# A change to a kernel

A Trainium2 kernel in Tile. Each change is traced through the code before it is run; then its result is given, and at the end why.

## The inputs

From the reference program:

~~~python
D_MODEL = 1024
BATCH = 1
SEQ = 1024
DEPTH = 1
HEAD_DIM = 64
ATTN_HEADS = 8
ATTN_WIDTH = ATTN_HEADS * HEAD_DIM
ROPE_DIM = HEAD_DIM // 4
ROPE_THETA = 500000.0
DILATED_PATTERNS = ((128, 1), (512, 4), (2048, 16))
HG_HEADS = 4
HG_EXPAND = 128
HG_VDIM = 128
HG_KDIM = HG_HEADS * HG_EXPAND
HG_WIDTH = HG_HEADS * HG_VDIM
HG_CHUNK = 64
MIX_WIDTH = ATTN_WIDTH + HG_WIDTH
IN_SIZES = (ATTN_WIDTH, ATTN_WIDTH, ATTN_WIDTH, HG_KDIM, HG_KDIM, HG_WIDTH, HG_WIDTH)
IN_COLS = sum(IN_SIZES)
D_FF = 2816
EPS = 1e-6
NEG_INF = -1e30
kernel_name = 'hymba_longnet_hgrn2_macaron_block'
_drawn_inputs = setup_inputs
def setup_inputs(seed: int = 0) -> dict:
    key = jax.random.key(seed)
    ks = jax.random.split(key, 20)
    f32 = jnp.float32
    def nrm(k, shape, fan_in):
        return jax.random.normal(k, shape, f32) * (fan_in ** -0.5)
    def gain(k, shape):
        return 1.0 + 0.02 * jax.random.normal(k, shape, f32)
    return {
        'x': jax.random.normal(ks[0], (BATCH, SEQ, D_MODEL), f32),
        'ffn1_norm': gain(ks[1], (DEPTH, D_MODEL)),
        'ffn1_w1': nrm(ks[2], (DEPTH, D_MODEL, D_FF), D_MODEL),
        'ffn1_w3': nrm(ks[3], (DEPTH, D_MODEL, D_FF), D_MODEL),
        'ffn1_w2': nrm(ks[4], (DEPTH, D_FF, D_MODEL), D_FF),
        'mix_norm': gain(ks[5], (DEPTH, D_MODEL)),
        'w_in': nrm(ks[6], (DEPTH, D_MODEL, IN_COLS), D_MODEL),
        'q_norm': gain(ks[7], (DEPTH, HEAD_DIM)),
        'k_norm': gain(ks[8], (DEPTH, HEAD_DIM)),
        'hg_lb_logits': 0.1 * jax.random.normal(ks[9], (DEPTH + 1, HG_KDIM), f32),
        'hg_out_norm': gain(ks[10], (DEPTH, HG_VDIM)),
        'w_out': nrm(ks[11], (DEPTH, MIX_WIDTH, D_MODEL), MIX_WIDTH),
        'ffn2_norm': gain(ks[12], (DEPTH, D_MODEL)),
        'ffn2_w1': nrm(ks[13], (DEPTH, D_MODEL, D_FF), D_MODEL),
        'ffn2_w3': nrm(ks[14], (DEPTH, D_MODEL, D_FF), D_MODEL),
        'ffn2_w2': nrm(ks[15], (DEPTH, D_FF, D_MODEL), D_FF),
    }
def setup_inputs(seed=0):
    import zlib
    import numpy as np
    out = dict(_drawn_inputs(seed))
    spreads = {}
    factors = {'ffn1_norm': 5.018,
     'mix_norm': 3.17,
     'q_norm': 8.0,
     'k_norm': 8.0,
     'hg_out_norm': 6.46,
     'ffn2_norm': 7.812}
    for name, (base, spread) in spreads.items():
        noise = np.random.default_rng([zlib.crc32(name.encode()), seed]).standard_normal(out[name].shape)
        drawn = base * np.exp(spread * noise) if base else spread * noise
        out[name] = __import__('jax').numpy.asarray(drawn.astype(out[name].dtype))
    for name, factor in factors.items():
        out[name] = (out[name] * factor).astype(out[name].dtype)
    return out
~~~

## The kernel

This version passes the check below. Parts that the changes do not touch are left out, as marked.

~~~python
from contextlib import ExitStack
from functools import partial
from itertools import chain
import numpy as np
import concourse.bass as bass
import concourse.tile as tile
from concourse import mybir
from concourse.masks import make_identity
from concourse._compat import with_exitstack
F32 = mybir.dt.float32
F32R = mybir.dt.float32r
I32 = mybir.dt.int32
# ... lines 13 to 16 left out
PSUM = bass.MemoryType.PSUM
DRAM = bass.MemoryType.DRAM
P = 128
S = 1024
D = 1024
FF = 2816
NT = S // P
KT = D // P
FT = FF // P
HD = 64
NPAIR = 4
HG = 4
# ... lines 29 to 32 left out
MIDDLE = """X2 X1 X0 f00 X3 f01 f10 M34 q20 me0 po0 f11 f20 q21 f21 q22 M35 M36 M37 me2 xn0 p0 me1 po1 xn1 q0 X4 M30 po2 xn2
a0 b0 M31 c0 d0 p1 q1 M32 c1 d1 M33 a1 f30 M44 f31 b1 p2 q2 q23 me3 M45 c2 d2 po3 xn3 X5 a2 M46 M47 b2
# ... lines 35 to 39 left out
j7 x7 P10 u7 v7 Q00 m7 Q01 a10 d10 a11 C10 A11 D11 y7 P11 z7 C11 d11 O00 O01 Q10 O10 Q11 O11"""
# ... lines 41 to 43 left out
BTAG = ("b00", "b01", "b10", "b11")
# ... lines 45 to 48 left out
TPOOL = [(t, 1) for t in range(3, 8)]
HORDER = (0, 1, 2, 3, 4, 5, 6, 7, 8, 9, 10, 12, 13, 14, 11, 15)
HSEQ = "ppppppppppppppppppppppppppppppppppppppppppppppppprpprprpppprppprpppprpppprprppppprprppppprprpprprppppprppppppppppppprrpppprppppprprpppppprpppprrpprrppprprprrppprprppprprpprprppprpppppppppppppprpppppppprppprprpppppprprpprprpprrpprrprrrppprpprrprprppprpprpppprppppppppppprprpppprprpprppprppprprpprprrprrprpppprprprprprrprrprrrrpppppprpprprpprprprrppp"
ORDEREDH = {mybir.EngineType.PE}
CHUNKS = (2, 3, 3, 3)
# ... lines 54 to 61 stand in the diff
q2 me3 q24 D01 p1 po3 X6 b2 q1 c2 me4 xn3 po4 a1 G00 c1 d2 q25 p3 xn4 q3 G10 a3 swap q26 me5 d1 p4 po5 X7
b3 q4 g4 S00 xn5 a00 c3 A00 me6 d00 p5 A10 D00 q5 i4 b1 i5 j4 q27 P00 e5 me7 D10 f5 G11 h4 e4 l4 P01 po7
d3 C00 m4 n5 xn7 a01 f4 g5 o5 Q00 C01 d01 A11 po6 k4 n4 xn6 w4 u4 p7 o4 O00 x4 p6 a10 v4 q7 e6 q6 i7
k5 P10 f6 y4 h5 u5 z4 i6 l5 v5 w5 n6 D11 Q01 C10 d10 m5 a11 k6 d11 u6 x5 e7 g6 P11 v6 f7 y5 o6 z5
# ... lines 66 to 74 stand in the diff
ORDERED1 = {mybir.EngineType.SP, mybir.EngineType.PE, mybir.EngineType.DVE, mybir.EngineType.Activation, mybir.EngineType.Pool}
ORDERED = {mybir.EngineType.PE}
CH = 64
NCH = S // CH
EPS = 1e-6
# ... lines 80 to 82 left out
def hymba_kernel(ctx: ExitStack, tc: tile.TileContext, a, out, stop=None):
    nc = tc.nc
    mm = nc.tensor.matmul
    cst = ctx.enter_context(tc.tile_pool(name="cst", bufs=1))
    ident = cst.tile([P, P], F32, name="ident")
    make_identity(nc, ident)
    nhalf = cst.tile([P, 8], F32, name="nhalf")
    nc.vector.memset(nhalf, -0.5)
    eps_t = cst.tile([P, 1], F32, name="eps_t")
# ... lines 92 to 98 stand in the diff
    def split(rhi, rlo, src, eng=None):
        nc.scalar.copy(rhi, src)
        (eng or nc.vector).tensor_sub(rlo, src, rhi.bitcast(F32))
    def halves(x):
        return x[:, 0:512], x[:, 512:1024]
    def flat(x):
        return x.rearrange("p a b -> p (a b)")
    def rms(t, x_t, junk, wk, eps=EPS):
        ss = wk.tile([P, 1], F32, tag="ss", name=f"ss{t}", bufs=2)
        nc.scalar.activation(junk, x_t, AF.Square, accum_out=ss)
        ms = wk.tile([P, 1], F32, tag="ms", name=f"ms{t}", bufs=2)
        nc.vector.tensor_scalar(ms, ss, 1.0 / D, eps, op0=ALU.mult, op1=ALU.add)
        rstd = wk.tile([P, 1], F32, tag="rstd", name=f"rstd{t}", bufs=2)
        nc.gpsimd.tensor_tensor(out=rstd, in0=ms, in1=nhalf[:, 0:1], op=ALU.pow)
        return rstd
    def normed(t, x_t, gain_bc, wk, bufs=2, eps=EPS):
        rstd = rms(t, x_t, wk.tile([P, D], BF16, tag="junk", name=f"junk{t}"), wk, eps)
        xn = wk.tile([P, D], F32, tag="x", name=f"xn{t}", bufs=bufs)
        nc.vector.scalar_tensor_tensor(xn, x_t, rstd, gain_bc, op0=ALU.mult, op1=ALU.mult)
        return xn
    def transposed(t, xn, ps, tag, bufs):
        res = []
        for g in range(2):
            pt = ps.tile([P, 4, P], F32, tag=tag, name=f"pt{t}_{g}", bufs=bufs)
            for k in range(4):
                nc.tensor.transpose(pt[:, k, :], xn[g][:, k * P:(k + 1) * P], ident)
            res.append(pt)
        return res
    def token_pieces(t, xn, cb, tmp, ps, tag, bufs):
        s, v = t % 4, {}
        def unit(c, j):
            return cb[c][:, s, j, :]
        def val(c, j):
            return unit(c, j).bitcast(F32)
        def turn(g):
            def go():
                pt = ps.tile([P, 4, P], F32, tag=tag, name=f"pt{t}_{g}", bufs=bufs)
                for k in range(4):
                    nc.tensor.transpose(pt[:, k, :], xn()[g][:, k * P:(k + 1) * P], ident)
                v[g] = flat(pt)
            return go
# ... lines 140 to 142 left out
        def high(c, n):
            return lambda: nc.scalar.copy(unit(c, 0), v[n])
# ... lines 145 to 149 left out
        else:
            t1, t2, t3, t4 = (("t", i) for i in range(4))
            r |= {"e": lambda: nc.vector.tensor_sub(temp(0), v[0], val(0, 0)),
                  "f": lambda: nc.gpsimd.tensor_sub(v[t1], v[t1], val(0, 1)),
                  "g": lambda: nc.scalar.copy(temp(2), v[0]),
# ... lines 155 to 164 left out
    def load_gain(name, wk):
        g = wk.tile([P, D], F32, tag="gain", name=f"gain_{name}")
        nc.scalar.dma_start(g, a[name])
        return g
    def operands(pl, order):
        return {c: pl.tile([P, 4, 2, 512], F32R, name=f"cb{c}") for c in order}
    def token_side(t, xn, cb, tmp, ps, tag, bufs):
        s = t % 4
        def unit(c, j):
            return cb[c][:, s, j, :]
        def val(c, j):
            return unit(c, j).bitcast(F32)
        p1, p2 = [flat(p) for p in transposed(t, xn, ps, tag, bufs)]
        if t < 4:
            split(unit(0, 0), unit(0, 1), p1)
            split(unit(1, 0), unit(1, 1), p2)
# ... lines 181 to 185 left out
        nc.scalar.copy(x12, p1)
        nc.vector.tensor_sub(t3, p2, x12)
        split(unit(2, 0), unit(2, 1), p2)
        nc.vector.tensor_sub(t2, p2, t1)
        split(unit(5, 0), unit(5, 1), t3, nc.gpsimd)
        split(unit(3, 0), unit(3, 1), t1, TEng(nc))
        split(unit(4, 0), unit(4, 1), t2)
        t4 = tmp(3)
# ... lines 194 to 202 stand in the diff
            raws[fp, wi, c] = flat(r[:, 0:4, :]), flat(r[:, 4:8, :])
        def parts(src, eng=None):
            w = wa.tile([P, 2, 512], F32R, tag="w", name="wparts", bufs=4)
            split(w[:, 0, :], w[:, 1, :], src, eng)
            return w
        def product(bank, w, c, start):
            for k in range(4):
                ks = slice(k * P, k * P + P)
# ... lines 211 to 227 stand in the diff
        def early(fp, wi):
            if (fp, wi) not in whole:
                begin(fp, wi)
            a12 = raws[fp, wi, 0][1]
            bank = ps.tile([P, 4, P], F32, tag="y", name=f"ba{fp}_{wi}", bufs=6)
            product(bank, whole.pop((fp, wi)), 0, True)
# ... lines 234 to 243 stand in the diff
                load(fp, wi, 1)
            (a11, a12), (a21, a22) = raws[fp, wi, 0], raws.pop((fp, wi, 1))
            s1, s2, s3, s4 = (wc.tile([P, 512], F32, tag="s", name=f"s{j}", bufs=4) for j in range(4))
            nc.gpsimd.tensor_add(s1, a21, a22)
            nc.gpsimd.tensor_sub(s2, s1, a11)
            nc.gpsimd.tensor_sub(s3, a11, a21)
            nc.gpsimd.tensor_sub(s4, a12, s2)
            prepared[fp, wi] = a22, s1, s2, s3, s4
        def late(fp, wi, a12=None, defer=None):
            if (fp, wi) not in prepared:
                prepare(fp, wi)
            bank, c1 = first.pop((fp, wi))
            a22, s1, s2, s3, s4 = prepared.pop((fp, wi))
            bb = ps.tile([P, 4, P], F32, tag="y", name=f"bb{fp}_{wi}", bufs=6)
            bc = ps.tile([P, 4, P], F32, tag="y", name=f"bc{fp}_{wi}", bufs=6)
# ... lines 259 to 285 stand in the diff
                def go():
                    v[n] = wa.tile([P, 2, 512], F32R, tag="w", name="wparts", bufs=4)
                    nc.scalar.copy(v[n][:, 0, :], raws[fp, wi, 0][c])
                return go
            def low(n, c):
                def go():
                    eng = nc.gpsimd if (i, n + key) in LPOOL else nc.vector
                    eng.tensor_sub(v[n][:, 1, :], raws[fp, wi, 0][c], v[n][:, 0, :].bitcast(F32))
                return go
            def p1():
                v["b"] = ps.tile([P, 4, P], F32, tag="y", name=f"ba{fp}_{wi}", bufs=6)
                product(v["b"], v["w"], 0, True)
            def copy():
                c1 = half(f"c1{fp}_{wi}")
                nc.scalar.copy(c1, flat(v["b"]))
                first[fp, wi] = v["b"], c1
# ... lines 302 to 308 stand in the diff
                    "a" + key: high("v", 1), "d" + key: low("v", 1), "Q" + key: p2, "O" + key: done,
                    "S" + key: lambda: prepare(fp, wi, True)}
        begun = {}
        def rest():
            for fp in range(FT // 2):
                for wi in range(2):
                    defer = [] if (fp, wi) == (FT // 2 - 1, 1) else None
                    if (fp, wi) in begun:
                        late(fp, wi)
                    else:
                        late(fp, wi, early(fp, wi), defer)
# ... lines 320 to 336 stand in the diff
        def work(n):
            for _ in range(n):
                if todo:
                    todo.pop(0)[1]()
        def prep(ch, b):
            n = CHUNKS[ch]
            (b11, b12), (b21, b22) = (b[0, 0], b[0, 1]), (b[1, 0], b[1, 1])
            o = {}
            t2 = sg.tile([P, 3, 512], F32, tag="t2", name=f"t2_{ch}")[:, 0:n, :]
            def first(k):
                def go():
                    nc.gpsimd.tensor_sub(b12[:, k, :], b22[:, k, :], b12[:, k, :])
                    nc.gpsimd.tensor_add(t2[:, k, :], b12[:, k, :], b11[:, k, :])
                return go
            early.extend(first(k) for k in range(n))
            src = {0: b11, 4: t2, 1: b21, 5: b12, 3: b11, 6: b21, 2: b22}
            def step(c):
                o[c] = so.tile([P, 3, 2, 512], F32R, tag=f"o{c}", name=f"o{c}_{ch}")
                def piece(k):
                    def go():
                        while early:
                            early.pop(0)()
                        split(o[c][:, k, 0, :], o[c][:, k, 1, :], src[c][:, k, :],
                              nc.gpsimd if (c, k) in (BPOOL if ch else BPOOL0) else None)
                        if c == 0:
                            nc.gpsimd.tensor_sub(b11[:, k, :], b22[:, k, :], t2[:, k, :])
                        elif c == 1:
                            nc.gpsimd.tensor_sub(b21[:, k, :], b21[:, k, :], t2[:, k, :])
# ... lines 365 to 411 stand in the diff
                if new:
                    bank[x] = ps.tile([P, 512], F32, tag="y", name=f"y{x}{ch}_{q}", bufs=6)
                v, c = parts.pop((p, j)), ORDER[j]
                while any(w[0] == (ch, c) for w in todo):
# ... lines 416 to 422 stand in the diff
                    steps[ch + 1](c)
            base = c1 if ch == 0 else None
# ... lines 425 to 431 stand in the diff
                    if ch > 0:
                        for r, d in ((0, 1), (1, 1), (1, 0)):
                            nc.gpsimd.tensor_add(y[r, d], y[r, d], c1)
                elif j == 1:
                    add(0, 1, "b", base)
                elif j == 2:
                    if ch == 0:
                        nc.scalar.copy(y[0, 0], bank["a"])
                    else:
                        add(0, 0, "a")
                elif j == 3:
                    add(1, 1, "b", base)
                elif j == 4:
                    add(1, 1, "c")
                elif j == 5:
# ... lines 447 to 478 stand in the diff
                        b = load(ch + 1)
                    else:
                        last()
                if q == EQ and ch + 1 < nch:
                    ops[ch + 1], steps[ch + 1] = prep(ch + 1, b)
                if (ch, q) in XADD:
                    for t in (2 * XADD[ch, q], 2 * XADD[ch, q] + 1):
                        for hf in range(2):
                            cs = slice(hf * 512, hf * 512 + 512)
                            todo.append((None, plus(t, hf, acc[t][:, cs], cs)))
                pair(p)
                if ch == nch - 1:
                    two = [finish(t, acc[t]) for t in (2 * q + 1, 2 * q)]
                    todo.extend((None, g) for gs in zip(*two) for g in gs)
        return work
    big = ctx.enter_context(ExitStack())
    st = ctx.enter_context(ExitStack())
    cb = operands(pool("cb1", st=big), ORDER[:5])
    sx = ExitStack()
    xp = pool("xin", st=sx)
    x_in = [xp.tile([P, D], F32, name=f"x{t}") for t in range(4)]
# ... lines 500 to 507 stand in the diff
        stat, todo = {}, {}
        def fetch(t):
            if t >= 4:
                x_in.append(wk.tile([P, D], F32, tag="xi", name=f"x{t}", bufs=4))
            nc.sync.dma_start(x_in[t], a["x"][t])
            if t == 0:
                nc.sync.dma_start(g1, a["ffn1_norm"])
        def square(t):
            stat[t] = wk.tile([P, 1], F32, tag="ss", name=f"ss{t}", bufs=8)
            nc.scalar.activation(wk.tile([P, D], BF16, tag="junk", name=f"junk{t}"), x_in[t], AF.Square, accum_out=stat[t])
        def mean(t):
            ms = wk.tile([P, 1], F32, tag="ms", name=f"ms{t}", bufs=8)
            nc.vector.tensor_scalar(ms, stat[t], 1.0 / D, EPS, op0=ALU.mult, op1=ALU.add)
            stat[t] = ms
        def power(t):
            rstd = wk.tile([P, 1], F32, tag="rstd", name=f"rstd{t}", bufs=8)
            nc.gpsimd.tensor_tensor(out=rstd, in0=stat[t], in1=nhalf[:, 0:1], op=ALU.pow)
            stat[t] = rstd
        def scale(t):
            nc.vector.scalar_tensor_tensor(x_in[t], x_in[t], stat[t], g1, op0=ALU.mult, op1=ALU.mult)
        def swap():
            sx.close()
            cb.update(operands(pool("cb1b", st=big), ORDER[5:]))
        for t in range(NT):
            todo |= {k + str(t): partial(f, t) for k, f in (("X", fetch), ("q2", square), ("me", mean), ("po", power), ("xn", scale))}
            todo |= token_pieces(t, lambda t=t: halves(x_in[t]), cb,
                                 lambda i: wk.tile([P, 512], F32, tag=f"tmp{i}", name=f"t{i}", bufs=TB[i]), ps,
                                 *(("tr", 2), ("y", 6))[t % 2])
        todo["swap"] = swap
        for fp in range(2):
            for wi in range(2):
                todo |= pieces(fp, wi)
        with tc.manual_schedule(engines=ORDERED1):
# ... lines 541 to 549 stand in the diff
    so = pool("y1o", st=big)
    for c in ORDER:
        so.tile([P, 3, 2, 512], F32R, tag=f"o{c}", name=f"o{c}_")
    ac = pool("y1c", st=st, side="right")
    wk = pool("n1b", st=st, side="right")
# ... lines 555 to 571 stand in the diff
                cs = slice(hf * 512, hf * 512 + 512)
# ... lines 573 to 579 stand in the diff
    for hf in range(2):
        hH.append(hp_.tile([P, KT, 512], F32R, name=f"hH{hf}"))
        hL.append(hp_.tile([P, KT, 512], F32R, name=f"hL{hf}"))
    def across(t):
        for g, pt in enumerate(transposed(t, halves(normal[t]), ps, "y", 6)):
            ks, tsl = slice(4 * g, 4 * g + 4), slice(t % 4 * P, (t % 4 + 1) * P)
            split(hH[t // 4][:, ks, tsl], hL[t // 4][:, ks, tsl], pt)
    sig = pool("sig", st=big).tile([P, 512], F32, name="sig")
    hw = []
    def begin():
        raw = wa.tile([P, KT, P], F32, tag="raw", name="hraw", bufs=NRAW[0])
        nc.sync.dma_start(raw, a["w_hg"][0])
        for c in range(2):
            hw.append(wa.tile([P, 2, 512], F32R, tag="w", name=f"hw_{c}", bufs=4))
            split(hw[c][:, 0, :], hw[c][:, 1, :], flat(raw[:, 4 * c:4 * c + 4, :]), nc.gpsimd)
    def ahead():
        u = ps.tile([P, 512], F32, tag="tr", name="pj_", bufs=2)
        for k in range(KT):
            ks = slice(k % 4 * P, (k % 4 + 1) * P)
            for wj, r in ((0, hH), (0, hL), (1, hH)):
                mm(u, hw[k // 4][:, wj, ks], r[0][:, k, :],
                   start=(k == 0 and (wj, r) == (0, hH)), stop=(k == KT - 1 and wj == 1))
        nc.scalar.activation(sig, u, AF.Sigmoid)
    with tc.manual_schedule(engines=ORDEREDT):
        for what in TAIL:
            if what == "b":
                begin()
            elif what == "p":
                ahead()
            elif what < 0:
                rest(-what)
            else:
                across(what)
    st.close()
# ... lines 614 to 616 left out
    mp = mx.enter_context(tc.tile_pool(name="mix", bufs=1, side="right", reuse_waits="tile"))
# ... lines 618 to 620 left out
    mp = mc.enter_context(tc.tile_pool(name="mixc", bufs=1, side="right", reuse_waits="tile"))
# ... lines 622 to 648 left out
    ww = mc.enter_context(tc.tile_pool(name="ww", bufs=1, side="right", reuse_waits="tile"))
    with ExitStack() as st:
        hp = st.enter_context(tc.tile_pool(name="hg", bufs=2, side="right", reuse_waits="tile"))
        ps = st.enter_context(tc.tile_pool(name="psh", bufs=2, space=PSUM, reuse_waits="tile"))
# ... lines 653 to 659 left out
        def weights(j):
            w = []
            for c in range(2):
                raw = ww.tile([P, 4, P], F32, tag="raw", name=f"hraw{j}_{c}", bufs=3)
                last = nc.sync.dma_start(raw, a["w_hg"][j, :, 4 * c:4 * c + 4, :])
                w.append(ww.tile([P, 2, 4, P], F32R, tag="w", name=f"hw{j}_{c}", bufs=4))
                split(w[c][:, 0], w[c][:, 1], raw, nc.gpsimd if j in HPOOL else None)
            return w, last
        w0, last = weights(0)
        with tc.issue_after(last.ins):
            constants()
        def wide(n, bufs=2):
            return hp.tile([P, S], F32, tag=n, name=n, bufs=bufs)
        head = [{} for _ in range(HG)]
        def project(j):
            w = w0 if j == 0 else weights(j)[0]
            u = []
            for hf in range(2):
# ... lines 678 to 680 left out
                u.append(ps.tile([P, 512], F32, tag="pj", name=f"pj{j}_{hf}", bufs=3))
# ... lines 682 to 726 left out
        def gate(h, u):
            for c in range(2):
                nc.scalar.activation(mixR[:, h, c * 512:c * 512 + 512], u[c], AF.Silu)
            head[h]["gate"] = True
            for go in head[h].pop("then", []):
                go()
        def recur(h):
# ... lines 734 to 752 left out
            def finish(half):
# ... lines 754 to 772 left out
            tail = None
            for t in range(NT):
                half, q = divmod(t, 4)
                if t + 1 < NT:
                    within(t + 1)
                if q == 0:
                    R[half] = ps.tile([P, 4, P], F32, tag="R", name=f"R{h}_{half}")
                r = R[half]
                mm(r[:, q, :], v[:, t, :], am[t], start=True, stop=False, skip_group_check=True)
                for c in range(2):
# ... lines 783 to 790 left out
                        ns = hp.tile([P, P], F32, tag="st", name=f"st{h}_{n}", bufs=3)
# ... lines 792 to 794 left out
                    if tail is not None:
                        if next(tail, 0) == 0:
                            tail = None
                if q == 3:
                    tail = finish(half)
# ... lines 800 to 803 left out
        todo = {"p": chain(*(project(j) for j in HORDER)), "r": chain(*(recur(h) for h in range(HG)))}
# ... lines 805 to 812 left out
    with ExitStack() as st:
        ap = st.enter_context(tc.tile_pool(name="at", bufs=2, side="right", reuse_waits="tile"))
        ps = st.enter_context(tc.tile_pool(name="psa", bufs=2, space=PSUM, reuse_waits="tile"))
        wt, kv, qs, prob = {}, {}, {}, {}
        def weights(pr):
            for k in range(0, KT, 2):
                raw = ww.tile([P, 2, 384], F32, tag="raw", name=f"araw{pr}_{k}", bufs=3)
# ... lines 820 to 925 left out
        def go(g, n=1):
# ... lines 927 to 929 left out
        steps = [(pr, t) for pr in range(NPAIR) for t in range(NT)]
        weights(0)
        gc = None
        with tc.manual_schedule(engines=ORDERED):
            for i in range(len(steps) + 4):
# ... lines 935 to 940 left out
                if i == len(steps):
                    big.close()
                    cb = operands(pool("cb2", st=big), (2, 3, 4, 5))
                for g in (SEQL.get(i) or SEQT[i % NT]) + 8 * "osab":
                    go(d[g])
                for t, u in TAKE[i - len(steps)] if i >= len(steps) else ():
                    v = [cb[2 * (1 + t // 4) + u][:, t % 4, j, :].rearrange("p (m c) -> p m c", m=4) for j in range(2)]
                    split(v[0], v[1], (mixA, mixR)[u][:, :, t * P:(t + 1) * P], nc.gpsimd if (t, u) in TPOOL else None)
                if i < len(steps) and steps[i][1] == NT - 1 and steps[i][0] + 1 < NPAIR:
                    weights(steps[i][0] + 1)
    mc.close()
    mx.close()
    cb.update(operands(pool("cb2b", st=big), (0, 1)))
    s4 = ctx.enter_context(ExitStack())
    s5 = ctx.enter_context(ExitStack())
    sg = pool("y2s", st=s4, side="right")
    wk = pool("n2", st=s4, side="right")
    with ExitStack() as st:
        op = pool("po", st=st, side="right")
        ps = pool("pso", st=s5, space=PSUM)
        order = (4, 5, 6, 7, 0, 1, 2, 3)
        wo, py, xo, xn = {}, {}, {}, {}
        for m in (2, 1, 0, 7, 6, 5, 4, 3):
            op.tile([P, 2, 2, 512], F32R, tag=f"w{m}", name=f"w{m}_")
        def mixed(t, m, j):
            return cb[2 * (1 + t // 4) + m // 4][:, t % 4, j, (m % 4) * P:(m % 4) * P + P]
        def banks(t):
            for hf in range(2):
                py[t, hf] = ps.tile([P, 512], F32, tag="y", name=f"po{t}_{hf}", bufs=6)
        def products(t, m, order=order):
            for l, j in ((0, 0), (0, 1), (1, 0)):
                for hf in range(2):
                    mm(py[t, hf], mixed(t, m, l), wo[m][:, hf, j, :],
                       start=(m == order[0] and (l, j) == (0, 0)), stop=(m == order[-1] and l == 1))
        stat, part = {}, {}
        def fetch(t):
            xo[t] = sg.tile([P, 3, 512], F32, tag=BTAG[t % 4], name=f"xo2{t}")
            nc.sync.dma_start(flat(xo[t][:, 0:2, :]), xs[0][t])
        def total(t, hf):
            nc.vector.scalar_tensor_tensor(xo[t][:, hf, :], py[t, hf], 2.0, xo[t][:, hf, :], op0=ALU.mult, op1=ALU.add)
        def square(t):
            c, junk = flat(xo[t][:, 0:2, :]), xo[t][:, 2, :].bitcast(BF16)
            stat[t] = wk.tile([P, 1], F32, tag="ss", name=f"ss{t}", bufs=8)
            nc.scalar.activation(junk, c, AF.Square, accum_out=stat[t])
            nc.scalar.dma_start(xs[1][t], c)
        def mean(t):
            ms = wk.tile([P, 1], F32, tag="ms", name=f"ms{t}", bufs=8)
            nc.vector.tensor_scalar(ms, stat[t], 1.0 / D, 4 * EPS, op0=ALU.mult, op1=ALU.add)
            stat[t] = ms
        def power(t):
            rstd = wk.tile([P, 1], F32, tag="rstd", name=f"rstd{t}", bufs=8)
            nc.gpsimd.tensor_tensor(out=rstd, in0=stat[t], in1=nhalf[:, 0:1], op=ALU.pow)
            stat[t] = rstd
        def scale(t):
            if t < NT - 1:
                c = flat(xo[t][:, 0:2, :])
# ... lines 997 to 1003 stand in the diff
        def unit(t, m):
            o = order if t < NT - 1 else LASTM
            if m == o[0]:
                banks(t)
            products(t, m, o)
# ... lines 1009 to 1018 stand in the diff
                    part.update(pieces(fp, wi))
        part["swap"] = swap
        for t in range(NT):
            part |= {k + str(t): partial(f, t) for k, f in (("X", fetch), ("q2", square), ("me", mean), ("po", power), ("xn", scale))}
            part |= {f"f{t}{hf}": partial(total, t, hf) for hf in range(2)}
            part |= {f"M{t}{m}": partial(unit, t, m) for m in range(KT)}
            part |= token_pieces(t, lambda t=t: xn[t], cb, lambda i, t=t: (*xn[t], xo[t][:, 2, :], xn[t][0])[i], ps,
                                 *(("y", 6) if t in OTHER else ("tr", 2)))
        with tc.manual_schedule(engines=ORDEREDO):
            for t in range(3):
                banks(t)
            for n, m in enumerate(order):
                wo[m] = op.tile([P, 2, 2, 512], F32R, tag=f"w{m}", name=f"wo{m}")
                for hf in range(2):
                    if (2 * n + hf) % 3 == 0:
                        raws = sg.tile([P, 3, 512], F32, tag=("t2", "b01")[(2 * n + hf) // 3 % 2], name=f"oraw{m}_{hf}")
                    raw = raws[:, (2 * n + hf) % 3, :]
                    last = nc.sync.dma_start(raw, a["w_out"][m][:, hf * 512:hf * 512 + 512])
                    split(wo[m][:, hf, 0, :], wo[m][:, hf, 1, :], raw)
                for t in range(3):
                    products(t, m)
            cb.update(operands(pool("cb2c", st=big), (6,)))
            with tc.issue_after(last.ins):
                g3 = flat(sg.tile([P, 3, 512], F32, tag="t2", name="g3")[:, 0:2, :])
                nc.sync.dma_start(g3, a["ffn2_norm"])
# ... lines 1044 to 1056 stand in the diff
        so = pool("y2o", st=s2)
        for c in ORDER:
# ... lines 1059 to 1065 stand in the diff
            x_t = sg.tile([P, D], F32, tag=BTAG[t % 4], name=f"xo{t}")
            def half(hf):
                def go():
                    cs = slice(hf * 512, hf * 512 + 512)
                    nc.scalar.activation(x_t[:, cs], acc[:, cs], AF.Copy, scale=0.5)
# ... lines 1071 to 1077 stand in the diff
        r = [w[0].reshape(KT, P, FT, P).transpose(2, 1, 0, 3) for w in (w1, w3)]
        return c(np.stack(r, axis=1))
    def row(v):
        return c(np.broadcast_to(v.reshape(1, -1), (P, v.size)))
    win = i["w_in"][0].reshape(KT, P, 7, 4, P)
    heads = np.stack([win[:, :, s] for s in (4, 3, 5, 6)], axis=3)
    pairs = np.stack([win[:, :, s] for s in (0, 1, 2)], axis=3)
    d = {
        "x": c(i["x"].reshape(NT, P, D)),
        "ffn1_w13": w13(i["ffn1_w1"], i["ffn1_w3"]),
        "ffn2_w13": w13(i["ffn2_w1"], i["ffn2_w3"]),
        "ffn1_w2": c(i["ffn1_w2"].reshape(FT, P, D)),
        "ffn2_w2": c(i["ffn2_w2"].reshape(FT, P, D)),
        "w_hg": c(heads.transpose(2, 3, 1, 0, 4).reshape(16, P, KT, P)),
        "w_at": c(pairs.transpose(2, 1, 0, 3, 4).reshape(NPAIR, P, KT, 384)),
        "w_out": c(i["w_out"].reshape(KT, P, D)),
# ... lines 1094 to 1112 left out
def kernel(**inputs):
# ... lines 1114 to 1121 left out
    out = nc.dram_tensor("out_x", (NT, P, D), F32, kind="ExternalOutput").ap()
# ... lines 1123 to 1126 left out
~~~

## The check

Each version is built for the chip and then run in the instruction-level simulator with its race detector on. The run must end, and the outputs must be finite and agree with the reference within bounds. A version can fail by a data race, a semaphore race, a deadlock, NaN or inf, wrong values, a read of memory that it has not written, or a refusal by the build. The simulator fills memory that was never written with NaN and refuses most reads of bytes that still belong to an earlier tile. Tile gives a tile its slot at its first write; tiles of one tag take their slots in the order in which the code first writes them, while other ready work may be reordered; a deadlock over slots is found when the kernel is built.

## Change 1, to the kernel above

~~~diff
--- before.py
+++ after.py
@@ -54,8 +54,12 @@
 PLACE = [(c, k) for c, n in enumerate(CHUNKS) for k in range(n)]
 NRAW = (4, 4)
 BPOOL = ((2, 1), (2, 2))
-WORK = ('1103241040040014132000401213211330222030200100031114014111141333444122320130220112404201243001003400120241112101', '3022220041031104012400202120422222003030002110101310144101134340444104142021412302204301112123122112132112210101')
-EARLY = ('1003002000100011110002030012100121100010013103111000121231201201100000132101000230121102001003100010123001120002', '3003101000010000130003020011200132001000013103302010030112321201000010032200010110012201200021021010001011311121')
+NC = 6
+NGO = 2
+GTAGS = ("w", "go", "w", "go", "w", "w", "raw", "raw", "raw", "raw")
+AHEAD = 8
+WORK = ((1,) * 7, (1,) * 7, (1,) * 7, (2,) * 7)
+EARLY = ((0,) * 7, (0, 1, 0, 1, 0, 1, 0), (0,) * 7, (0,) * 7)
 EQ = 1
 TB = (2, 1, 1, 1)
 START = """X0 X2 X1 q20 G01 me0 po0 q22 xn0 X3 q21 me2 p0 po2 X4 q0 xn2 a0 A01 c0 me1 H00 b0 po1 q23 d0 xn1 p2 X5 a2
@@ -66,9 +70,7 @@
 n7 j7 w6 o7 Q10 C11 h6 x6 k7 l6 j5 u7 m6 O01 y6 Q11 v7 O10 z6 g7 h7 w7 j6 l7 O11 m7 x7 y7 z7"""
 HPOOL = (0, 1)
 XADD = {(1, 1): 0, (1, 2): 1, (2, 1): 2, (2, 2): 3}
-FIRST = ((4, 1, 5), (0, 2, 4))
 BPOOL0 = ()
-SYNC = (10,)
 TAIL = (0, 1, 2, "b", -1, 3, -1, -1, -1, 4, 5, "p", 7, 6)
 ORDEREDT = {mybir.EngineType.PE, mybir.EngineType.DVE, mybir.EngineType.Activation, mybir.EngineType.Pool}
 ORDEREDY = {mybir.EngineType.PE, mybir.EngineType.DVE, mybir.EngineType.Activation, mybir.EngineType.Pool}
@@ -92,7 +94,7 @@
     nc.vector.memset(eps_t, EPS)
     dram = ctx.enter_context(tc.tile_pool(name="dram", bufs=1, space=DRAM))
     xs = [[dram.tile([P, D], F32, name=f"xs{i}_{t}") for t in range(NT)] for i in range(2)]
-    gd = [[[dram.tile([P, 2, 2 * n, 256], F32, name=f"gd{i}_{c}_{j}") for j in range(2)] for c, n in enumerate(CHUNKS)]
+    gd = [[[dram.tile([P, 4, n, 2 * P], F32, name=f"gd{i}_{c}_{j}") for j in range(7)] for c, n in enumerate(CHUNKS)]
           for i in range(2)]
     def pool(name, bufs=1, st=ctx, **kw):
         return st.enter_context(tc.tile_pool(name=name, bufs=bufs, reuse_waits="tile", **kw))
@@ -194,9 +196,10 @@
         nc.gpsimd.tensor_sub(t4, val(1, 0), t2)
         nc.gpsimd.tensor_add(t4, t4, val(1, 1))
         split(unit(6, 0), unit(6, 1), t4)
-    def hidden(i, cb, wa, wb, wc, ps, nraw=4):
+    def hidden(i, cb, wa, wb, wc, go, sg, ps, nraw=4):
         w13 = a[f"ffn{i + 1}_w13"]
-        raws, first, gates, whole, loads = {}, {}, {}, {}, []
+        raws, first, gates, whole, loads, ahead = {}, {}, {}, {}, [], {}
+        waiting = []
         def load(fp, wi, c):
             r = wa.tile([P, KT, P], F32, tag="raw", name=f"raw{fp}_{wi}_{c}", bufs=nraw)
             loads.append(nc.sync.dma_start(r, w13[2 * fp + c, wi]))
@@ -211,17 +214,64 @@
                 for wj, bj in ((0, 0), (0, 1), (1, 0)):
                     mm(bank, w[:, wj, ks], cb[c][:, :, bj, ks], start=(start and k == 0 and (wj, bj) == (0, 0)),
                        stop=(k == 3 and wj == 1), skip_group_check=True)
-        def half(n, tag="c", bufs=8):
-            return wb.tile([P, 512], F32, tag=tag, name=n, bufs=bufs)
-        def out(fp, wi, r, c, ap, res):
+        def half(n):
+            return wb.tile([P, 512], F32, tag="c", name=n, bufs=NC)
+        def gate(fp, r):
+            if (fp, r) not in gates:
+                gates[fp, r] = sg[0].tile([P, 3, 512], F32, tag=BTAG[(2 * fp + r) % 4], name=f"g{fp}_{r}")
+            return gates[fp, r]
+        def out(fp, wi, r, c, ap, early=False):
+            if early:
+                if wi == 0:
+                    ahead[fp] = go.tile([P, 512], F32, tag="go", name=f"u{fp}", bufs=NGO)
+                g = ahead[fp]
+            else:
+                g = gate(fp, r)[:, c, :]
             if wi == 0:
-                nc.scalar.activation(res, ap, AF.Silu)
-                gates[fp, r, c] = res
-                return
-            g = gates.pop((fp, r, c))
-            (nc.vector if (r, c) in ((0, 0), (1, 1)) else nc.gpsimd).tensor_mul(g, g, ap)
+                nc.scalar.activation(g, ap, AF.Silu)
+            else:
+                (nc.vector if (r, c) in ((0, 0), (1, 1)) else nc.gpsimd).tensor_mul(g, g, ap)
+        def tail(fp):
             ch, k = PLACE[fp]
-            (nc.sync if fp in SYNC else nc.scalar).dma_start(gd[i][ch][c][:, :, 2 * k + r, :], g.rearrange("p (a b) -> p a b", a=2))
+            if fp in ahead:
+                nc.scalar.copy(gate(fp, 0)[:, 0, :], ahead.pop(fp))
+            g = [gate(fp, r) for r in range(2)]
+            v = [flat(g[r][:, 0:2, :]).rearrange("p (q e t) -> p e q t", e=2, t=P) for r in range(2)]
+            a11, a21, a12, a22 = v[0][:, 0], v[0][:, 1], v[1][:, 0], v[1][:, 1]
+            s1, s2 = (g[r][:, 2, :].rearrange("p (q t) -> p q t", t=P) for r in range(2))
+            last = fp == FT // 2 - 1
+            def emit(c, src, q0, q1):
+                def put():
+                    n = q1 - q0
+                    if last:
+                        w = wc.tile([P, n, 2, P], F32R, tag="s", name=f"go{fp}_{c}_{q0}", bufs=4)
+                    else:
+                        w = go.tile([P, n, 2, P], F32R, tag="go", name=f"go{fp}_{c}", bufs=NGO)
+                    split(w[:, :, 0, :], w[:, :, 1, :], src[:, q0:q1, :])
+                    nc.sync.dma_start(gd[i][ch][c][:, q0:q1, k, :], w.bitcast(F32).rearrange("p q a t -> p q (a t)"))
+                return put
+            def sums():
+                nc.gpsimd.tensor_add(s1, a21, a22)
+                nc.gpsimd.tensor_sub(a21, a11, a21)
+                nc.gpsimd.tensor_sub(s2, s1, a11)
+            def fourth():
+                nc.gpsimd.tensor_sub(s1, a12, s2)
+            def both(c, src):
+                return [emit(c, src, 0, 2), emit(c, src, 2, 4)] if last else [emit(c, src, 0, 4)]
+            sums()
+            r = []
+            for c, src in ((3, s1), (0, a11), (4, s2), (5, a21)):
+                r += both(c, src)
+            f = both(1, a12)
+            f[0] = (lambda go_on: lambda: (fourth(), go_on()))(f[0])
+            r += f
+            for c, src in ((6, a22), (2, s1)):
+                r += both(c, src)
+            return r
+        def some(n=1):
+            for _ in range(n):
+                if waiting:
+                    waiting.pop(0)()
         def begin(fp, wi):
             load(fp, wi, 0)
             whole[fp, wi] = parts(raws[fp, wi, 0][0], nc.gpsimd if (i, fp, wi) in EPOOL else None)
@@ -234,10 +284,12 @@
             c1 = half(f"c1{fp}_{wi}")
             nc.scalar.copy(c1, flat(bank))
             first[fp, wi] = bank, c1
+            some()
             return a12, bank
         def early2(fp, wi, a12, bank):
             product(bank, parts(a12), 1, False)
-            out(fp, wi, 0, 0, flat(bank), half(f"u{fp}", "u", 2) if wi == 0 else None)
+            out(fp, wi, 0, 0, flat(bank))
+            some()
         prepared = {}
         def prepare(fp, wi, loaded=False):
             if not loaded:
@@ -259,27 +311,34 @@
             u2, u3 = half(f"u2{fp}_{wi}"), half(f"u3{fp}_{wi}")
             product(bb, parts(s2), 4, True)
             nc.vector.tensor_add(u2, flat(bb), c1)
+            some()
             if a12 is not None:
                 early2(fp, wi, *a12)
             product(bb, parts(s3), 5, False)
             nc.vector.tensor_add(u3, flat(bb), c1)
+            some()
             product(bc, parts(s1), 3, True)
             nc.vector.tensor_add(u3, flat(bc), u3)
-            out(fp, wi, 1, 1, u3, u3)
+            out(fp, wi, 1, 1, u3)
+            some()
             product(bb, parts(a22), 6, False)
             def one():
                 nc.vector.tensor_add(c1, flat(bb), c1)
-                out(fp, wi, 1, 0, c1, c1)
+                out(fp, wi, 1, 0, c1)
             def two():
                 nc.vector.tensor_add(u2, flat(bc), u2)
-                out(fp, wi, 0, 1, u2, u2)
+                out(fp, wi, 0, 1, u2)
             if defer is None:
                 one()
             product(bc, parts(s4), 2, False)
             if defer is None:
                 two()
+                if wi == 1:
+                    some(len(waiting))
+                    waiting.extend(tail(fp))
             else:
-                defer += [one, two]
+                some(len(waiting))
+                defer += [one, two, lambda: tail(fp)]
         def pieces(fp, wi):
             v, key = {}, f"{fp}{wi}"
             def high(n, c):
@@ -302,7 +361,7 @@
             def p2():
                 product(v["b"], v["v"], 1, False)
             def done():
-                out(fp, wi, 0, 0, flat(v["b"]), half(f"u{fp}", "u", 2) if wi == 0 else None)
+                out(fp, wi, 0, 0, flat(v["b"]), True)
                 begun[fp, wi] = True
             return {"G" + key: lambda: load(fp, wi, 0), "H" + key: lambda: load(fp, wi, 1),
                     "A" + key: high("w", 0), "D" + key: low("w", 0), "P" + key: p1, "C" + key: copy,
@@ -320,17 +379,21 @@
             return defer
         return pieces, rest
     ORDER = (0, 4, 1, 5, 3, 6, 2)
-    def staging(i, sg):
+    def staging(i, sg, wa):
         def load(ch):
             n, f0 = CHUNKS[ch], 2 * sum(CHUNKS[:ch])
             b = {}
             for d, e in ((0, 0), (1, 0), (1, 1), (0, 1)):
-                b[e, d] = sg.tile([P, 3, 512], F32, tag=f"b{e}{d}", name=f"b{e}{d}_{ch}")[:, 0:n, :]
+                if ch == 0:
+                    b[e, d] = wa.tile([P, 2, 512], F32, tag="raw", name=f"b{e}{d}_{ch}", bufs=NRAW[i])
+                else:
+                    b[e, d] = sg.tile([P, 3, 512], F32, tag=f"b{e}{d}", name=f"b{e}{d}_{ch}")
+                b[e, d] = b[e, d][:, 0:n, :]
                 nc.sync.dma_start(b[e, d], a[f"ffn{i + 1}_w2"][f0 + e:f0 + 2 * n:2, :, d * 512:d * 512 + 512]
                                   .rearrange("k p d -> p k d"))
             return b
         return load
-    def back(i, b, load, sg, wa, wb, wc, so, ac, ps, before, plus, last, finish):
+    def back(i, b, load, sg, wa, wb, go, so, ac, ps, before, plus, last, finish):
         acc = {t: ac.tile([P, D], F32, name=f"acc{i}_{t}") for t in reversed(range(NT))}
         nch = len(CHUNKS)
         todo, early = [], []
@@ -365,47 +428,21 @@
                     return go
                 todo.extend(((ch, c), piece(k)) for k in range(n))
             return o, step
-        def sums(ch, q):
-            n = CHUNKS[ch]
-            a1, a2 = [], []
-            for e, l in ((0, a1), (1, a2)):
-                r = wa.tile([P, 3, 256], F32, tag="raw", name=f"ar{ch}_{q}_{e}", bufs=NRAW[i])
-                nc.sync.dma_start(r[:, 0:n, :], gd[i][ch][q // 2][:, q % 2, e::2, :])
-                l += [r[:, 0:n, 0:P], r[:, 0:n, P:2 * P]]
-            (a11, a21), (a12, a22) = a1, a2
-            yield
-            s1, s2 = (wc.tile([P, 3, P], F32, tag="s", name=f"ys{j}", bufs=4)[:, 0:n, :] for j in (1, 2))
-            nc.gpsimd.tensor_add(s1, a21, a22)
-            nc.gpsimd.tensor_sub(s2, s1, a11)
-            yield {0: a11, 4: s2, 1: a12}
-            nc.gpsimd.tensor_sub(a21, a11, a21)
-            yield {5: a21, 3: s1, 6: a22}
-            s4 = wc.tile([P, 3, P], F32, tag="s", name="ys4", bufs=4)[:, 0:n, :]
-            nc.gpsimd.tensor_sub(s4, a12, s2)
-            yield {2: s4}
         seq = [(ch, q) for ch in range(nch) for q in range(4)]
-        gens, srcs, parts, banks, ops, steps = {}, {}, {}, {}, {}, {}
-        def start(p):
+        parts, banks, ops, steps = {}, {}, {}, {}
+        def fetch(g):
+            p, j = divmod(g, 7)
             if p < len(seq):
-                gens[p] = sums(*seq[p])
-                next(gens[p])
-                srcs[p] = {}
-        def more(p):
-            if p < len(seq):
-                srcs[p].update(next(gens[p]))
-        def parted(p, j):
-            if j >= 7:
-                p, j = p + 1, j - 7
-            if p < len(seq):
-                n = CHUNKS[seq[p][0]]
-                w = wa.tile([P, 2, 512], F32R, tag="w", name="wparts", bufs=4)
-                v = [w[:, l, 0:n * P].rearrange("p (k t) -> p k t", k=n) for l in range(2)]
-                split(v[0], v[1], srcs[p][ORDER[j]])
-                parts[p, j] = v
+                (ch, q), tag = seq[p], GTAGS[g % len(GTAGS)]
+                n = CHUNKS[ch]
+                pl, bufs = (go, NGO) if tag == "go" else (wa, 4)
+                w = pl.tile([P, 3, 2, P], F32R, tag=tag, name=f"gp{ch}_{q}_{j}", bufs=bufs)[:, 0:n]
+                nc.sync.dma_start(w.bitcast(F32).rearrange("p k a t -> p k (a t)"), gd[i][ch][ORDER[j]][:, q])
+                parts[p, j] = w
         def pair(p):
             ch, q = seq[p]
             n = CHUNKS[ch]
-            c1 = wb.tile([P, 512], F32, tag="c", name=f"yc{ch}_{q}", bufs=8)
+            c1 = wb.tile([P, 512], F32, tag="c", name=f"yc{ch}_{q}", bufs=NC)
             y = {(r, d): acc[2 * q + r][:, d * 512:d * 512 + 512] for r in range(2) for d in range(2)}
             bank = {}
             def product(j, x, new):
@@ -416,7 +453,7 @@
                     work(1)
                 for k in range(n):
                     for wj, bj in ((0, 0), (0, 1), (1, 0)):
-                        mm(bank[x], v[wj][:, k, :], ops[ch][c][:, k, bj, :],
+                        mm(bank[x], v[:, k, wj, :], ops[ch][c][:, k, bj, :],
                            start=(new and k == 0 and (wj, bj) == (0, 0)),
                            stop=(k == n - 1 and wj == 1), skip_group_check=True)
                 if q == 3 and ch + 1 < nch:
@@ -425,7 +462,7 @@
             def add(r, d, x, base=None):
                 nc.vector.tensor_add(y[r, d], bank[x], y[r, d] if base is None else base)
             for j, (x, new) in enumerate((("a", True), ("b", True), ("a", False), ("b", False), ("c", True), ("b", False), ("c", False))):
-                parted(p, j + 2)
+                fetch(7 * p + j + AHEAD)
                 product(j, x, new)
                 if j == 0:
                     nc.scalar.copy(c1, bank["a"])
@@ -447,32 +484,24 @@
                     add(1, 0, "b", base)
                 else:
                     add(0, 1, "c")
-                if j == 0:
-                    start(p + 2)
-                elif j in (3, 4, 5):
-                    more(p + 1)
-                for _ in range(int(EARLY[i][7 * p + j])):
+                for _ in range(EARLY[q][j]):
                     if early:
                         early.pop(0)()
-                work(int(WORK[i][7 * p + j]))
+                work(WORK[q if p else 3][j])
         with tc.manual_schedule(engines=ORDEREDY):
             ops[0], steps[0] = prep(0, b)
             while early:
                 early.pop(0)()
-            start(0)
-            start(1)
-            more(0)
-            parted(0, 0)
+            for g in range(AHEAD):
+                fetch(g)
             for c in ORDER:
                 steps[0](c)
-            work(FIRST[i][0])
+            work(4)
             before[0]()
-            work(FIRST[i][1])
-            parted(0, 1)
+            work(2)
             before[1]()
-            more(0)
-            work(FIRST[i][2])
-            more(0)
+            work(8)
+            todo.extend((None, g) for g in before[2]())
             for p, (ch, q) in enumerate(seq):
                 if q == 0:
                     if ch + 1 < nch:
@@ -500,8 +529,10 @@
     wa = pool("f1a", st=st, side="right")
     wc = pool("f1c", st=st, side="right")
     wb = pool("f1b", st=st, side="right")
+    go_ = pool("f1g", st=st, side="right")
+    sgs = []
     ps = pool("ps1", st=st, space=PSUM)
-    pieces, rest = hidden(0, cb, wa, wb, wc, ps, NRAW[0])
+    pieces, rest = hidden(0, cb, wa, wb, wc, go_, sgs, ps, NRAW[0])
     with ExitStack() as s2:
         wk = pool("n1", st=s2, side="right")
         g1 = wk.tile([P, D], F32, tag="gain", name="g1")
@@ -541,9 +572,10 @@
             for n in START.split():
                 todo.pop(n)()
     sg = pool("y1s", st=st, side="right")
-    load = staging(0, sg)
+    sgs.append(sg)
+    load = staging(0, sg, wa)
+    rest1 = rest()
     b = load(0)
-    rest1 = rest()
     if stop == "u1":
         return
     big.close()
@@ -555,17 +587,17 @@
     g2 = []
     def gain():
         for hf in range(2):
-            g2.append(wb.tile([P, 512], F32, tag="u", name=f"g2_{hf}", bufs=2))
+            g2.append(wc.tile([P, 512], F32, tag="s", name=f"g2_{hf}", bufs=4))
             nc.scalar.dma_start(g2[hf], a["mix_norm"][:, hf * 512:hf * 512 + 512])
     def plus1(t, hf, acc, cs):
-        x_t = wb.tile([P, 512], F32, tag="c", name=f"xo{t}_{hf}", bufs=8)
+        x_t = wb.tile([P, 512], F32, tag="c", name=f"xo{t}_{hf}", bufs=NC)
         nc.sync.dma_start(x_t, a["x"][t][:, cs])
         return lambda: nc.vector.scalar_tensor_tensor(acc, x_t, 2.0, acc, op0=ALU.mult, op1=ALU.add)
     def done1(t, acc):
         normal[t] = acc
         rstd = []
         def one():
-            rstd.append(rms(t, acc, wb.tile([P, D], BF16, tag="c", name=f"junk{t}", bufs=8), wk, 4 * EPS))
+            rstd.append(rms(t, acc, wb.tile([P, D], BF16, tag="c", name=f"junk{t}", bufs=NC), wk, 4 * EPS))
             nc.scalar.dma_start(xs[0][t], acc)
         def two():
             for hf in range(2):
@@ -573,7 +605,7 @@
                 nc.vector.scalar_tensor_tensor(acc[:, cs], acc[:, cs], rstd[0], g2[hf], op0=ALU.mult, op1=ALU.mult)
         return one, two
     normal = {}
-    rest = back(0, b, load, sg, wa, wb, wc, so, ac, ps, rest1, plus1, gain, done1)
+    rest = back(0, b, load, sg, wa, wb, go_, so, ac, ps, rest1, plus1, gain, done1)
     big.close()
     hp_ = pool("hplain", st=big)
     hH, hL = [], []
@@ -997,7 +1029,7 @@
                 xn[t] = halves(c)
                 nc.vector.scalar_tensor_tensor(c, c, stat[t], g3, op0=ALU.mult, op1=ALU.mult)
                 return
-            xn[t] = [pools[0].tile([P, 512], F32, tag="c", name=f"xn{t}_{hf}", bufs=8) for hf in range(2)]
+            xn[t] = [pools[0].tile([P, 512], F32, tag="c", name=f"xn{t}_{hf}", bufs=NC) for hf in range(2)]
             for hf in range(2):
                 nc.vector.scalar_tensor_tensor(xn[t][hf], xo[t][:, hf, :], stat[t], halves(g3)[hf],
                                                op0=ALU.mult, op1=ALU.mult)
@@ -1009,10 +1041,10 @@
         pools = []
         def swap():
             st.close()
-            wb, wa, wc = pools[:] = [pool(n, st=s4, side="right") for n in ("f2b", "f2a", "f2c")]
+            wb, wa, wc, go = pools[:] = [pool(n, st=s4, side="right") for n in ("f2b", "f2a", "f2c", "f2g")]
             for _ in range(4):
                 wa.tile([P, 2, 512], F32R, tag="w", name="w_", bufs=4)
-            pieces, rest = hidden(1, cb, wa, wb, wc, ps)
+            pieces, rest = hidden(1, cb, wa, wb, wc, go, [sg], ps)
             pools.append(rest)
             for fp in range(2):
                 for wi in range(2):
@@ -1044,13 +1076,13 @@
         with tc.manual_schedule(engines=ORDERED1):
             for n in MIDDLE.split():
                 part.pop(n)()
-    wb, wa, wc, rest = pools
+    wb, wa, wc, go_, rest = pools
     if stop == "ahead2":
         return
     with ExitStack() as s2:
-        load = staging(1, sg)
+        load = staging(1, sg, wa)
+        rest2 = rest()
         b = load(0)
-        rest2 = rest()
         if stop == "u2":
             return
         big.close()
@@ -1059,7 +1091,7 @@
             so.tile([P, 3, 2, 512], F32R, tag=f"o{c}", name=f"o{c}_")
         ac = pool("y2c", st=s2, side="right")
         def plus2(t, hf, acc, cs):
-            x_t = wb.tile([P, 512], F32, tag="c", name=f"xo{t}_{hf}", bufs=8)
+            x_t = wb.tile([P, 512], F32, tag="c", name=f"xo{t}_{hf}", bufs=NC)
             nc.sync.dma_start(x_t, xs[1][t][:, cs])
             return lambda: nc.vector.tensor_add(acc, acc, x_t)
         def done2(t, acc):
@@ -1071,7 +1103,7 @@
                     nc.sync.dma_start(out[t, :, cs], x_t[:, cs])
                 return go
             return half(1 - t % 2), half(t % 2)
-        back(1, b, load, sg, wa, wb, wc, so, ac, ps, rest2, plus2, lambda: None, done2)(4)
+        back(1, b, load, sg, wa, wb, go_, so, ac, ps, rest2, plus2, lambda: None, done2)(4)
 def _lay_out(i):
     c = np.ascontiguousarray
     def w13(w1, w3):
~~~

### Trace

1. Hunks in order, effects only.
- Constants: `NC`, `NGO`, `GTAGS`, `AHEAD`; `WORK`/`EARLY` become tables by q; `FIRST`, `SYNC` go.
- `gd`: seven DRAM tiles per chunk, `[P, 4, n, 256]`.
- `hidden`: pools `go`, `sg`; gates move to `sg` tags `BTAG`; `tail` forms the seven sources, splits and stores them; `half` drops to 6 "c" slots, "u" goes.
- `pieces`: the early (0,0) quarter goes to "go".
- `staging`: chunk 0 uses tag "raw". `back`: `sums`/`parted` become `fetch`; the stationary operand is `v[:, k, wj, :]`.
- Setup: pools `f1g`, `f2g`; `load(0)` follows `rest()`; `g2` moves to tag "s".

2. Space. "c"+"u" was 8×2048+2×2048 = 20480 B; now "c" is 12288 B. "go" holds `[P, 4, 2, P]` fp32r = 4096 B, times 2 = 8192 B. The sum is 20480 B, unchanged. A "raw" tile `[P, 2, 512]` is 4096 B, as `[P, KT, P]`. `gp` tiles are 3072 B and fit "w", "raw" and "go". The last-pass tile `[P, 2, 2, P]` is 2048 B, as "s". No growth.

3. Do the sources mean the same? Old `gd` index was half c, q%2, then 256 columns split 128/128 into a11, a21, with r choosing a12, a22. New: `flat(g[r][:, 0:2, :])` as `(q e t)` gives q of 4, e of 2, t of 128 over the same 1024 columns; `v[0][:, 0]`=a11, `v[0][:, 1]`=a21, and r=1 gives a12, a22. `sums` forms s1=a21+a22, a21=a11-a21, s2=s1-a11; s2 does not use the overwritten a21. Old map: 0:a11, 4:s2, 1:a12, 5:a21, 3:s1, 6:a22, 2:s4. The new emits use the same pairs. s4 overwrites s1 in `fourth`, run at the head of emit 1, after emit 3 has read s1. Values agree.

4. Stored and fetched bytes. The store writes `[:, q0:q1, k, :]` as (a t), a being hi/lo; the fetch reads `[:, q]`, shape [P, n, 256], into `[P, n, 2, P]`; matmul takes `v[:, k, wj, :]`, a [128,128] block. fp=0 is (chunk 0, k 0); fp=5 is (2, 0); fp=10 is (3, 2). Every k and all seven c are written, with q 0:4, or 0:2 and 2:4 for fp=10. Nothing is fetched unwritten. Both sides of the DMA are viewed as F32, so no cast arises on the sync queue. The Trainium skill's DMA page allows casts from GpSimd only, and the `bitcast(F32)` closes that.

5. Is the fp32r bit pattern still rounded? Both halves are written by `split` into F32R tiles before the store, and the fetch copies bits. The values suit the matmul. Whether the builder demands an fp32r-typed producer for the operand is something the Trainium skill does not say; no printed line shows such a check.

6. Gate slots. fp uses b00/b01 when even, b10/b11 when odd, so fp+2 reuses fp. `tail(fp)` queues seven puts; each later `late`/`early` round runs them through `some()`, five per wi for ordinary fp, and `some(len(waiting))` at the end of fp+1 drains the rest. Thus all readers of fp's gates are written before fp+2's first write. fp=9's puts are drained before the `defer` branch of `late(10,1)`.

7. "go" slots. START and MIDDLE fill ahead[0] and ahead[1]: both slots. Can tail(0)'s emits starve? `tail(0)` first copies ahead[0] into the gate, freeing one slot; the seven emits pass singly through that slot while ahead[1] waits for tail(1). No emit depends on tail(1). By the time `fetch(1)` needs "go", tail(9) is drained, and tail(10) uses "s" instead. No cycle.

8. "c" slots, now 6. At `late(0,0)` four c1 tiles (00, 01, 10, 11) are live, plus u2 and u3: exactly 6, then c1 and both u tiles free. Later passes need fewer, 3 from `late(1,1)` on. In MIDDLE xn7 takes 2 besides the four c1: 6, and `z7` stands before `C11`. In `back`, XADD at (1,1) takes 4 plus one yc: 5. Are they gone before (1,2) takes four more? Count `todo`: p=3 pushes 3 per j and works 2, leaving 7; p=4 works one per j and its `while any` forces the last, leaving 0. At p=5 four adds are queued and one is worked per j, so they finish at j=3. The same holds at p=6. For chunk 2, p=7 leaves 7, p=8 clears them, p=9 and p=10 repeat. Six suffice.

9. Fetch rotation. Fetch h is coded before product h-8; its slot's previous owner, by tag counts w 4, go 2, raw 4, is h-10, whose product is two earlier. Middle trip h=57 ("raw") takes g=47's slot while product 49 follows. At the end `p < len(seq)` stops at 112. At the start g=6,7 on "raw" wait for the four chunk-0 b tiles; their readers are the 14 step pieces, worked 4+2+8=14 without needing those fetches. Closed.

10. The deferred tail. `before[2]()` runs sums for fp=10 and appends 14 puts to `todo`. Immediately after, p=0 with q==0 calls `load(1)`, which takes b00..b11 while the gate tiles g10_0/g10_1 still have readers coded later. Is this an early overwrite or a cycle? A tile's release depends on all its accessors, so the load waits. `WORK[q if p else 3]` gives 2×7=14 at p=0, so all puts are coded within pair(0). Those puts need "s" slots and SP stores; SP is absent from ORDEREDY, so the stores need not queue behind the waiting loads. load(1)'s first consumers are the Pool ops of `EARLY[1]` at p=1, after the puts. Chunk 3 is fetched from h=84, at p=10. No cycle.

11. Engines. GpSimd multiplies take c1/u2 in SBUF; (0,0) and (1,1) go to VectorE, the only one with a PSUM operand. `tail` on GpSimd touches SBUF only. `g2` in "s" comes from `last()` in chunk 3, after every "s" put is worked. Names: `sgs.append(sg)` precedes `rest()`; `pools` unpacks five; `rest` returns `defer`, now three entries, matching before[0..2].

12. Early ops. `EARLY[1]` gives three `first` pieces at q=1, matching n=3 after `prep`; `piece` flushes leftovers anyway. The matmul accumulation flags and PSUM tags are unchanged.

13. Weighing. No printed line leads to a failure. The riskiest new access is `load(1)` into the tags that still hold fp=10's gates, closed by the release on all accessors and by the 14 works of p=0. What stays open is a builder objection to DMA-filled fp32r operands and the slot scheduling across the long `todo`. The forecast is a pass.

Verdict before the run: it passes the check (chance of passing: 71 in 100).

### Result

The version passed the check. It also gave the right result on a Trainium2 chip.

## Why change 1 passed

A near version deadlocked:

~~~text
DeadlockException: Deadlock detected!
Tile b00_1_3816 (needed by I-3817, InstDMACopy from kernel.py::392) is waiting for a slot of tag 'b00' of pool 'y1s' (bufs=1); all of that tag's slots are held by g10_0_3493.
Tile b01_1_3818 (needed by I-3819, InstDMACopy from kernel.py::392) is waiting for a slot of tag 'b01' of pool 'y1s' (bufs=1); all of that tag's slots are held by g10_1_3535.
Tile b11_2_4201 (needed by I-4202, InstDMACopy from kernel.py::392) is waiting for a slot of tag 'b11' of pool 'y1s' (bufs=1); all of that tag's slots are held by b11_1_3820.
[cut]
~~~

From that version to this one:

~~~diff
--- before.py
+++ after.py
@@ -488,5 +488,5 @@
                     if early:
                         early.pop(0)()
-                work(WORK[q][j])
+                work(WORK[q if p else 3][j])
         with tc.manual_schedule(engines=ORDEREDY):
             ops[0], steps[0] = prep(0, b)
~~~

The weak place is the last gate pair. `defer += [one, two, lambda: tail(fp)]` leaves the 14 puts of fp 10 to `todo`, and they read `g10_0` and `g10_1`, which hold `b00` and `b01`. `load(1)` wants those slots at p=0. Tile releases a slot only after every accessor of its tile.

`work(WORK[q if p else 3][j])` gives 2×7=14 at p=0, so every put is coded before p=1, where `EARLY[1]` first issues Pool operations on the loaded `b12` (tag `b01`).

The near version's `WORK[q][j]` gives 7. Seven puts remain; p=1 works one at j=0, then j=1 pops `first(k)`. That Pool instruction waits for `b01_1`. `fourth()`, which reads `a12` and `s2` in `g10_1`, follows it on Pool, kept in order by `ORDEREDY`. `b01_1` waits for `g10_1`, which waits for `fourth()`: a cycle. `b00_1` waits for `g10_0` too, since `fourth()` writes `s1` there and emit 2, coded later, reads it. The message names those loads and holders; the Pool link is likely, read from the code. The `b11_2` line likely follows, since `b11_1` is never used up.

The trace in hindsight. The forecast was right, and step 10 decided it: 14 puts, `WORK[q if p else 3]`, and consumers only from `EARLY[1]` at p=1. The near version's message confirms that this count carries the case.

Step 9 is false in "their readers are the 14 step pieces": the two `first(k)` pieces of chunk 0 also read `b12`, `b22` and `b11`; they are popped before any fetch, so its conclusion stands.

Recounted and holding: 20480 B of pool space, five `some()` calls per wi, 7 left after p=3, fetch 84 at p=10. For this kernel the pass settles the two doubts left open in steps 5 and 13: its fp32r operands filled by DMA from `gd` build, and the slots across `todo` schedule without a cycle.

To carry over. When deferred work still reads a tile that holds the only slot of a tag which a later load reuses (`bufs=1`), count the deferred pieces coded before the first in-order instruction that needs that load; any reader left behind it on the same ordered engine closes a slot cycle.
